# Trace-time cost model for DMAs, and the start condition of the differential-attention tasks in the mixer

A Trainium2 kernel in Tile, reviewed for correctness before it was run.

## The reference

~~~python
import math
import jax, jax.numpy as jnp
from jax import lax
import numpy as np
D_MODEL = 1024
BATCH = 1
SEQ = 256
DEPTH = 2
MEM_LEN = 256
SSM_WIDTH = D_MODEL // 2
SSM_GROUP = 16
SSM_GROUPS = SSM_WIDTH // SSM_GROUP
SSM_STATE = 64
DIFF_WIDTH = D_MODEL - SSM_WIDTH
DIFF_HEADS = 4
DIFF_V_DIM = DIFF_WIDTH // DIFF_HEADS
DIFF_QK_DIM = DIFF_V_DIM // 2
MIX_WIDTH = SSM_WIDTH + DIFF_WIDTH
IN_PROJ_WIDTH = SSM_WIDTH + 3 * DIFF_WIDTH
XATTN_HEADS = 4
XATTN_HEAD_DIM = D_MODEL // XATTN_HEADS
D_FF = ((8 * D_MODEL // 3 + 127) // 128) * 128
NUM_BUCKETS = 32
MAX_DISTANCE = 128
Q_BLOCK = 128
EPS = 1e-6
kernel_name = "hybrid_s5_diffattn_macaron_decoder"
def rms_norm(x, gain):
    x32 = x.astype(jnp.float32)
    y = x32 * lax.rsqrt(jnp.mean(x32 * x32, axis=-1, keepdims=True) + EPS)
    return (y * gain.astype(jnp.float32)).astype(x.dtype)
def swiglu(x, w_gate, w_up, w_down):
    return (jax.nn.silu(x @ w_gate) * (x @ w_up)) @ w_down
def rel_bucket(rel):
    n = jnp.maximum(rel, 0)
    max_exact = NUM_BUCKETS // 2
    n_f = jnp.maximum(n, 1).astype(jnp.float32)
    large = max_exact + (jnp.log(n_f / max_exact) / math.log(MAX_DISTANCE / max_exact)
                         * (NUM_BUCKETS - max_exact)).astype(jnp.int32)
    large = jnp.minimum(large, NUM_BUCKETS - 1)
    return jnp.where(n < max_exact, n, large)
def s5_scan(u, lam_re, lam_im, b_re, b_im, c_re, c_im, d, log_dt):
    f32 = jnp.float32
    u32 = u.astype(f32)
    lam = lax.complex(jnp.minimum(lam_re.astype(f32), -1e-4), lam_im.astype(f32))
    dt = jnp.exp(log_dt.astype(f32))[:, None]
    lam_bar = jnp.exp(lam * dt)
    b = lax.complex(b_re.astype(f32), b_im.astype(f32))
    b_bar = ((lam_bar - 1.0) / lam)[:, :, None] * b
    bu = jnp.einsum('gph,blgh->blgp', b_bar, u32.astype(jnp.complex64))
    a = jnp.broadcast_to(lam_bar, (1, u.shape[1]) + lam_bar.shape)
    def combine(e_i, e_j):
        a_i, b_i = e_i
        a_j, b_j = e_j
        return a_j * a_i, a_j * b_i + b_j
    _, states = lax.associative_scan(combine, (a, bu), axis=1)
    c = lax.complex(c_re.astype(f32), c_im.astype(f32))
    return jnp.real(jnp.einsum('ghp,blgp->blgh', c, states)) + d.astype(f32) * u32
def diff_attention(q, k, v, lam, rel_bias):
    f32 = jnp.float32
    B, L = q.shape[0], q.shape[1]
    nb = L // Q_BLOCK
    scale = DIFF_QK_DIM ** -0.5
    k32 = k.astype(f32)
    v32 = v.astype(f32)
    q_blocks = q.astype(f32).reshape(B, nb, Q_BLOCK, DIFF_HEADS, 2, DIFF_QK_DIM).transpose(1, 0, 2, 3, 4, 5)
    starts = jnp.arange(nb, dtype=jnp.int32) * Q_BLOCK
    k_pos = jnp.arange(L, dtype=jnp.int32)
    table = rel_bias.astype(f32)
    def block(args):
        qb, start = args
        rel = (start + jnp.arange(Q_BLOCK, dtype=jnp.int32))[:, None] - k_pos[None, :]
        bias = table[rel_bucket(rel)].transpose(2, 0, 1)
        s = jnp.einsum('bqhmd,bkhmd->bhmqk', qb, k32) * scale + bias[None, :, None]
        s = jnp.where(rel >= 0, s, -jnp.inf)
        p = jax.nn.softmax(s, axis=-1)
        a = p[:, :, 0] - lam * p[:, :, 1]
        return jnp.einsum('bhqk,bkhe->bqhe', a, v32)
    out = lax.map(block, (q_blocks, starts))
    return out.transpose(1, 0, 2, 3, 4).reshape(B, L, DIFF_HEADS, DIFF_V_DIM)
def hybrid_mixer(u, w_in, lam_re, lam_im, b_re, b_im, c_re, c_im, d, log_dt, w_glu, b_glu,
                 ssm_out_norm, lq1, lk1, lq2, lk2, subln, w_out, rel_bias, lam_init):
    f32 = jnp.float32
    B, L, _ = u.shape
    z = u @ w_in
    o0 = SSM_WIDTH
    ssm_in = z[..., :o0].reshape(B, L, SSM_GROUPS, SSM_GROUP)
    q = z[..., o0:o0 + DIFF_WIDTH].reshape(B, L, DIFF_HEADS, 2, DIFF_QK_DIM)
    k = z[..., o0 + DIFF_WIDTH:o0 + 2 * DIFF_WIDTH].reshape(B, L, DIFF_HEADS, 2, DIFF_QK_DIM)
    v = z[..., o0 + 2 * DIFF_WIDTH:].reshape(B, L, DIFF_HEADS, DIFF_V_DIM)
    y = s5_scan(ssm_in, lam_re, lam_im, b_re, b_im, c_re, c_im, d, log_dt).reshape(B, L, SSM_WIDTH)
    y = jax.nn.gelu(y).astype(u.dtype) @ w_glu + b_glu
    y_val, y_gate = jnp.split(y, 2, axis=-1)
    y_ssm = rms_norm(y_val * jax.nn.sigmoid(y_gate), ssm_out_norm)
    lam = (jnp.exp(jnp.sum(lq1.astype(f32) * lk1.astype(f32)))
           - jnp.exp(jnp.sum(lq2.astype(f32) * lk2.astype(f32))) + lam_init)
    o = diff_attention(q, k, v, lam, rel_bias)
    o = rms_norm(o, subln) * (1.0 - lam_init)
    y_attn = o.reshape(B, L, DIFF_WIDTH).astype(u.dtype)
    return jnp.concatenate([y_ssm.astype(u.dtype), y_attn], axis=-1) @ w_out
def memory_cross_attention(hq, m, wq, wkv, wo):
    f32 = jnp.float32
    B, L, _ = hq.shape
    q = (hq @ wq).reshape(B, L, XATTN_HEADS, XATTN_HEAD_DIM)
    kv = (m @ wkv).reshape(B, m.shape[1], 2, XATTN_HEADS, XATTN_HEAD_DIM)
    s = jnp.einsum('bqhd,bkhd->bhqk', q.astype(f32), kv[:, :, 0].astype(f32)) * XATTN_HEAD_DIM ** -0.5
    p = jax.nn.softmax(s, axis=-1)
    o = jnp.einsum('bhqk,bkhd->bqhd', p, kv[:, :, 1].astype(f32)).astype(hq.dtype)
    return o.reshape(B, L, D_MODEL) @ wo
def setup_inputs(seed: int = 0) -> dict:
    key = jax.random.key(seed)
    ks = jax.random.split(key, 40)
    f32 = jnp.float32
    def nrm(k, shape, scale):
        return jax.random.normal(k, shape, f32) * scale
    def gain(k, shape):
        return 1.0 + 0.01 * jax.random.normal(k, shape, f32)
    Lr, D, F, G, P, H = DEPTH, D_MODEL, D_FF, SSM_GROUPS, SSM_STATE, SSM_GROUP
    lam_im0 = jnp.broadcast_to(math.pi * jnp.arange(P, dtype=f32), (Lr, G, P))
    return {
        "x": nrm(ks[0], (BATCH, SEQ, D), 1.0),
        "mem": nrm(ks[1], (BATCH, MEM_LEN, D), 1.0),
        "rel_bias": nrm(ks[2], (NUM_BUCKETS, DIFF_HEADS), 0.5),
        "ffn1_norm": gain(ks[3], (Lr, D)),
        "ffn1_w_gate": nrm(ks[4], (Lr, D, F), D ** -0.5),
        "ffn1_w_up": nrm(ks[5], (Lr, D, F), D ** -0.5),
        "ffn1_w_down": nrm(ks[6], (Lr, F, D), F ** -0.5),
        "mix_norm": gain(ks[7], (Lr, D)),
        "w_in": nrm(ks[8], (Lr, D, IN_PROJ_WIDTH), D ** -0.5),
        "ssm_lambda_re": -0.5 + 0.01 * jax.random.normal(ks[9], (Lr, G, P), f32),
        "ssm_lambda_im": lam_im0 + 0.01 * jax.random.normal(ks[10], (Lr, G, P), f32),
        "ssm_b_re": nrm(ks[11], (Lr, G, P, H), (2.0 * H) ** -0.5),
        "ssm_b_im": nrm(ks[12], (Lr, G, P, H), (2.0 * H) ** -0.5),
        "ssm_c_re": nrm(ks[13], (Lr, G, H, P), (2.0 * P) ** -0.5),
        "ssm_c_im": nrm(ks[14], (Lr, G, H, P), (2.0 * P) ** -0.5),
        "ssm_d": nrm(ks[15], (Lr, G, H), 1.0),
        "ssm_log_dt": jax.random.uniform(ks[16], (Lr, G), f32, math.log(1e-3), math.log(1e-1)),
        "ssm_w_glu": nrm(ks[17], (Lr, SSM_WIDTH, 2 * SSM_WIDTH), SSM_WIDTH ** -0.5),
        "ssm_b_glu": nrm(ks[18], (Lr, 2 * SSM_WIDTH), 0.01),
        "ssm_out_norm": gain(ks[19], (Lr, SSM_WIDTH)),
        "diff_lambda_q1": nrm(ks[20], (Lr, DIFF_QK_DIM), 0.1),
        "diff_lambda_k1": nrm(ks[21], (Lr, DIFF_QK_DIM), 0.1),
        "diff_lambda_q2": nrm(ks[22], (Lr, DIFF_QK_DIM), 0.1),
        "diff_lambda_k2": nrm(ks[23], (Lr, DIFF_QK_DIM), 0.1),
        "diff_subln": gain(ks[24], (Lr, DIFF_V_DIM)),
        "w_out": nrm(ks[25], (Lr, MIX_WIDTH, D), MIX_WIDTH ** -0.5),
        "xattn_norm": gain(ks[26], (Lr, D)),
        "mem_norm": gain(ks[27], (Lr, D)),
        "xattn_wq": nrm(ks[28], (Lr, D, D), D ** -0.5),
        "xattn_wkv": nrm(ks[29], (Lr, D, 2 * D), D ** -0.5),
        "xattn_wo": nrm(ks[30], (Lr, D, D), D ** -0.5),
        "ffn2_norm": gain(ks[31], (Lr, D)),
        "ffn2_w_gate": nrm(ks[32], (Lr, D, F), D ** -0.5),
        "ffn2_w_up": nrm(ks[33], (Lr, D, F), D ** -0.5),
        "ffn2_w_down": nrm(ks[34], (Lr, F, D), F ** -0.5),
        "final_norm": gain(ks[35], (D,)),
    }
def reference(x, mem, rel_bias, ffn1_norm, ffn1_w_gate, ffn1_w_up, ffn1_w_down, mix_norm, w_in,
              ssm_lambda_re, ssm_lambda_im, ssm_b_re, ssm_b_im, ssm_c_re, ssm_c_im, ssm_d,
              ssm_log_dt, ssm_w_glu, ssm_b_glu, ssm_out_norm, diff_lambda_q1, diff_lambda_k1,
              diff_lambda_q2, diff_lambda_k2, diff_subln, w_out, xattn_norm, mem_norm, xattn_wq,
              xattn_wkv, xattn_wo, ffn2_norm, ffn2_w_gate, ffn2_w_up, ffn2_w_down, final_norm):
    h = x
    for l in range(DEPTH):
        lam_init = 0.8 - 0.6 * math.exp(-0.3 * l)
        h = h + 0.5 * swiglu(rms_norm(h, ffn1_norm[l]), ffn1_w_gate[l], ffn1_w_up[l], ffn1_w_down[l])
        h = h + hybrid_mixer(rms_norm(h, mix_norm[l]), w_in[l], ssm_lambda_re[l], ssm_lambda_im[l],
                             ssm_b_re[l], ssm_b_im[l], ssm_c_re[l], ssm_c_im[l], ssm_d[l],
                             ssm_log_dt[l], ssm_w_glu[l], ssm_b_glu[l], ssm_out_norm[l],
                             diff_lambda_q1[l], diff_lambda_k1[l], diff_lambda_q2[l],
                             diff_lambda_k2[l], diff_subln[l], w_out[l], rel_bias, lam_init)
        h = h + memory_cross_attention(rms_norm(h, xattn_norm[l]), rms_norm(mem, mem_norm[l]),
                                       xattn_wq[l], xattn_wkv[l], xattn_wo[l])
        h = h + 0.5 * swiglu(rms_norm(h, ffn2_norm[l]), ffn2_w_gate[l], ffn2_w_up[l], ffn2_w_down[l])
    return rms_norm(h, final_norm)
_drawn_inputs = setup_inputs
def setup_inputs(seed=0):
    import zlib
    import numpy as np
    out = dict(_drawn_inputs(seed))
    spreads = {}
    factors = {'ffn1_norm': 8.0,
     'mix_norm': 4.982,
     'ssm_lambda_re': 64.0,
     'ssm_b_glu': 4.767,
     'ssm_out_norm': 25.875,
     'diff_lambda_q1': 3.381,
     'diff_subln': 25.104,
     'xattn_norm': 8.0,
     'mem_norm': 8.0,
     'ffn2_norm': 8.0,
     'final_norm': 34.676}
    for name, (base, spread) in spreads.items():
        noise = np.random.default_rng([zlib.crc32(name.encode()), seed]).standard_normal(out[name].shape)
        drawn = base * np.exp(spread * noise) if base else spread * noise
        out[name] = __import__('jax').numpy.asarray(drawn.astype(out[name].dtype))
    for name, factor in factors.items():
        out[name] = (out[name] * factor).astype(out[name].dtype)
    return out
~~~

## The kernel before

This version passed the check below.

Parts that the change does not touch are left out, as marked.

~~~python
import heapq
import math
from contextlib import ExitStack, contextmanager
import numpy as np
import concourse.bass as bass
import concourse.tile as tile
from concourse import mybir
from concourse.masks import make_identity
F32 = mybir.dt.float32
F32R = mybir.dt.float32r
BF16 = mybir.dt.bfloat16
I32 = mybir.dt.int32
AF = mybir.ActivationFunctionType
ALU = mybir.AluOpType
AX = mybir.AxisListType
L = 2
D = 1024
T = 256
DFF = 2816
NCH = DFF // 256
EPS = 1e-6
NGAIN = 45
GOFF = {"ffn1": 0, "mix": 8, "xattn": 16, "mem": 24, "ffn2": 32, "ssm": 40, "sub": 44}
MAGIC = 12582912.0
NUM_BUCKETS = 32
MAX_DISTANCE = 128
NEG = -1.0e30
LAG = 2
N_RAW = 4
N_W = 5
N_S4 = 12
N_T5 = 3
LEAD = 4.0
STEP = 1.28
MARGIN = 0.2
BURST = 0.8
GAP = 0.01
WARM = (8, 6)
ACCW = 0.8
TPW = 0.3
MMW = 0.8
START = (22.0, 34.0)
# ... lines 43 to 72 left out
                plan.append((nm + "_dn", l, n, "B", None, 2 * LAG))
        def chunk(nm, c, norm, skew):
            for kp in range(4):
                plan.append((nm, l, 4 * c + kp, "A", (norm, l, 2 * kp), skew))
        ffn("ffn1")
        for c in range(4):
            chunk("w_in", c, "mix", 4 if c == 0 else 1)
        for c in range(3):
            chunk("wkv", c, "mem", 1)
        for k in range(4):
            plan.append(("w_glu", l, k, "B", None, 4))
        for k in (4, 5, 6, 7, 0, 1, 2, 3):
            plan.append(("w_out", l, k, "B", ("ssm", l, k) if k < 4 else ("sub", l, 0), 4))
        for c in range(2):
            chunk("wq", c, "xattn", 4 if c == 0 else 1)
        chunk("wkv", 3, "mem", 1)
        for k in range(8):
            plan.append(("wo", l, k, "B", None, 4))
        ffn("ffn2")
    need, at, i = [], 0.0, 0
    while i < len(plan):
        n = plan[i][5]
        need += [at + STEP * k for k in range(n)]
        at += 2 * STEP * n
        i += n
    return plan, need
class Task:
    def __init__(self, gen, now):
        self.gen, self.t, self.done, self.waiters = gen, now, False, []
        self.pe = -1.0
class Clock:
    def __init__(self, nc):
        self.nc = nc
        self.now = 0.0
        self.busy = {"act": 0.0, "dve": 0.0, "pool": 0.0}
        self.heap = []
        self.seq = 0
        self.main = Task(None, 0.0)
        self.cur = self.main
        self.table = None
    def spawn(self, gen, at=None):
        t = Task(gen, self.now if at is None else at)
        self.push(t, t.t)
        return t
    def push(self, task, wake):
        self.seq += 1
        heapq.heappush(self.heap, (wake, self.seq, task))
    def resume(self, task):
        prev, self.cur = self.cur, task
        try:
            w = next(task.gen)
        except StopIteration:
            task.done = True
            for x in task.waiters:
                x.t = max(x.t, task.t)
                self.push(x, max(self.now, task.t))
        else:
            if w is None:
                self.push(task, max(task.t + MARGIN, self.now))
            elif isinstance(w, Task):
                if w.done:
                    task.t = max(task.t, w.t)
                    self.push(task, max(self.now, task.t))
                else:
                    w.waiters.append(task)
            else:
                self.push(task, w)
        self.cur = prev
    @contextmanager
    def aside(self):
        t = self.cur.t
        yield
        self.cur.t = t
    def run_due(self):
        now = self.now
        while self.heap and self.heap[0][0] <= now and self.now - now < BURST:
            self.resume(heapq.heappop(self.heap)[2])
    def wait(self, *tasks):
        for task in tasks:
            while not task.done:
                wake, _, x = heapq.heappop(self.heap)
                self.now = max(self.now, wake)
                self.resume(x)
    def step_idle(self):
        wake, _, x = heapq.heappop(self.heap)
        self.now = max(self.now, wake)
        self.resume(x)
    def drain(self):
        while self.heap:
            wake, _, x = heapq.heappop(self.heap)
            self.now = max(self.now, wake)
            self.resume(x)
    def engine(self, e, cost):
        t = self.cur
        start = max(self.busy[e], t.t + 0.13)
        self.busy[e] = start + cost
        t.t = start + cost
    def pe(self, cost):
        t = self.cur
        if t is not self.main and t.t > t.pe:
            self.now = max(self.now, t.t + 0.13)
        self.now += cost
        t.t = t.pe = max(t.t, self.now)
def width(ap):
    n = 1
    for s in ap.shape[1:]:
        n *= s
    return n
class Vector:
    def __init__(self, clock):
        self.c, self.e = clock, clock.nc.vector
    def _run(self, name, n, rate, *a, **k):
        r = getattr(self.e, name)(*a, **k)
        self.c.engine("dve", n * rate + 0.07)
        return r
    def tensor_tensor(self, out, *a, **k):
        return self._run("tensor_tensor", width(out), 1.04e-3, out, *a, **k)
    def scalar_tensor_tensor(self, out, *a, **k):
        return self._run("scalar_tensor_tensor", width(out), 1.04e-3, out, *a, **k)
    def tensor_tensor_scan(self, out, *a, **k):
        return self._run("tensor_tensor_scan", width(out), 1.04e-3, out, *a, **k)
    def tensor_scalar(self, out, *a, **k):
        return self._run("tensor_scalar", width(out), 0.52e-3, out, *a, **k)
    def tensor_copy(self, out, *a, **k):
        return self._run("tensor_copy", width(out), 0.52e-3, out, *a, **k)
    def memset(self, out, *a, **k):
        return self._run("memset", width(out), 0.3e-3, out, *a, **k)
    def reciprocal(self, out, *a, **k):
        return self._run("reciprocal", width(out), 1.04e-3, out, *a, **k)
    def tensor_reduce(self, out, in_, **k):
        return self._run("tensor_reduce", width(in_), 1.04e-3, out, in_, **k)
class Scalar:
    def __init__(self, clock):
        self.c, self.e = clock, clock.nc.scalar
    def activation(self, out, in_, func, **k):
        r = self.e.activation(out, in_, func, **k)
        cost = width(in_) * 0.833e-3 + 0.095 + (0.093 if k.get("accum_out") is not None else 0.0)
        if func not in (AF.Copy, AF.Square) and func != self.c.table:
            self.c.table = func
            cost += 1.28
        self.c.engine("act", cost)
        return r
    def dma_start(self, *a, **k):
        r = self.e.dma_start(*a, **k)
        self.c.engine("act", 0.05)
        self.c.cur.t += 2.2
        return r
class Pool:
    def __init__(self, clock):
        self.c, self.e = clock, clock.nc.gpsimd
    def __getattr__(self, name):
        f = getattr(self.e, name)
        def g(out, *a, **k):
            r = f(out, *a, **k)
            if name == "dma_start":
                self.c.engine("pool", 1.0)
                self.c.cur.t += 2.5
            else:
                self.c.engine("pool", width(out) * 2.2e-3 + 0.2)
            return r
        return g
class Tensor:
    def __init__(self, clock):
        self.c, self.e = clock, clock.nc.tensor
    def matmul(self, out, lhsT, rhs, **k):
        r = self.e.matmul(out, lhsT, rhs, **k)
        n = width(out)
        cost = n / 2400.0 + 0.0025
        if lhsT.dtype == F32:
            cost *= 4
            if lhsT.shape[0] <= 64:
                cost /= 2
        self.c.pe(max(cost, 0.027))
        return r
    def transpose(self, out, in_, ident):
        r = self.e.transpose(out, in_, ident)
        self.c.pe(0.109)
        return r
class Trunk:
    def __init__(self, ctx, tc, io):
        self.tc, self.io = tc, io
        self.c = Clock(tc.nc)
        self.v, self.a, self.g, self.p = Vector(self.c), Scalar(self.c), Pool(self.c), Tensor(self.c)
        P = lambda name, bufs, **kw: ctx.enter_context(tc.tile_pool(name=name, bufs=bufs, **kw))
        self.const = P("const", 1)
        self.xp = P("xp", 2)
        self.rawp = P("raw", N_RAW)
        self.hip = P("hi", N_W)
        self.lop = P("lo", N_W)
        self.tab = P("tab", 1)
        self.s4 = P("s4", N_S4)
        self.zp = P("zp", 4)
        self.gp = P("gp", 2)
        self.tp5 = P("tp5", N_T5)
        self.jp = P("jp", 1)
        self.sm = P("sm", 4)
        self.sp1 = P("sp1", 1)
        self.acc = P("acc", 4, space=bass.MemoryType.PSUM)
        self.mm = P("mm", 2, space=bass.MemoryType.PSUM)
        self.tp = P("tp", 2, space=bass.MemoryType.PSUM)
        self.dram = P("dram", 1, space=bass.MemoryType.DRAM)
        self.plan, self.need = stream_plan()
        self.main = 0.0
        self.upos = self.nload = self.nsplit = self.nfree = 0
        self.raw, self.w = {}, {}
        self.stream = Task(None, 0.0)
        self.nacc = self.nmm = 0
        self.accfree = [0.0, 0.0]
        self.mmfree = [0.0, 0.0]
        self.tpfree, self.tpown = [0.0, 0.0], {}
    def s4t(self, shape, dt=F32, name="s4"):
        return self.s4.tile(shape, dt, tag="s4", name=name)
    def t5t(self, name):
        return self.tp5.tile([128, 512], F32, tag="t5", name=name)
    def small(self, n, name):
        return self.sm.tile([128, n], F32, tag=f"{name}{n}", name=name)
    def tpt(self):
        p = self.tp.tile([128, 512], F32, tag="tp", name="tp")
        self.tpown[id(p)] = (p, len(self.tpfree))
        self.tpfree.append(math.inf)
        return p
    def tp_done(self, p):
        self.tpfree[self.tpown.pop(id(p))[1]] = self.c.cur.t
    def tp_wait(self):
        while self.tpfree[-2] + TPW > self.c.now:
            yield max(self.c.now + 0.01, min(self.tpfree[-2] + TPW, self.c.now + 0.3))
    def mmt(self):
        c = self.c
        while self.nmm >= 2 or (c.heap and c.heap[0][0] + MMW <= self.mmfree[0] > c.now + MMW):
            c.step_idle()
        self.mmfree.pop(0)
        self.nmm += 1
        return self.mm.tile([128, 512], F32, tag="mm", name="mm")
    def acct(self):
        assert self.nacc < 2
        self.nacc += 1
        self.accfree.pop(0)
        return [self.acc.tile([128, 512], F32, tag="acc", name="acc") for _ in range(2)]
    def acc_done(self):
        self.nacc -= 1
        self.accfree.append(self.c.cur.t)
    def mm_done(self):
        self.nmm -= 1
        self.mmfree.append(self.c.cur.t)
    def acc_wait(self):
        while self.nacc >= 2 or self.accfree[0] + ACCW > self.c.now:
            yield self.c.now + 0.25 if self.nacc >= 2 else self.accfree[0] + ACCW
    def acc_main(self):
        while self.nacc >= 2:
            self.c.step_idle()
        return self.acct()
    def xt(self):
        return [self.xp.tile([128, 8, 128], F32R, tag=k, name=k) for k in ("xh", "xl")]
    def copy(self, out, in_, scale=1.0):
        self.a.activation(out, in_, AF.Copy, scale=scale)
    def split(self, hi, lo, src):
        self.a.activation(hi, src, AF.Copy)
        self.v.tensor_tensor(lo, src, hi.bitcast(F32), op=ALU.subtract)
    def rstd(self, r, ssq, n, wd):
        self.g.tensor_scalar(r, ssq, 1.0 / wd, EPS, op0=ALU.mult, op1=ALU.add)
        self.g.tensor_tensor(r, r, self.mhalf[:, 0:n], op=ALU.pow)
    def square_sum(self, src, acc):
        j = self.jp.tile([128, 1024], BF16, tag="junk", name="junk")
        self.a.activation(j[:, 0:width(src)], src, AF.Square, accum_out=acc)
    def transpose4(self, src, cols):
        p = self.tpt()
        for i, c in enumerate(cols):
            self.p.transpose(p[:, 128 * i:128 * i + 128], src[:, c:c + 128], self.ident)
        return p
    def fork(self, *gens):
        return [self.c.spawn(g, self.c.cur.t) for g in gens]
    def feed(self, least=-1):
        c = self.c
        prev, c.cur = c.cur, self.stream
        n = len(self.plan)
        while self.nsplit < 2 * n:
            u, q = divmod(self.nsplit, 2)
            if u >= self.nfree + N_W or (u > least and self.need[u] + q * STEP / 2 > self.main + LEAD):
                break
            self.split_next()
        c.cur = prev
    def split_next(self):
        u, q = divmod(self.nsplit, 2)
        self.load_to(u + 1)
        self.split_unit(u, q)
        self.nsplit += 1
        self.load_to(u + N_RAW + q)
    def load_to(self, m):
        while self.nload < min(m, len(self.plan)):
            r = self.rawp.tile([128, 1024], F32, tag="raw", name="raw")
            self.tc.nc.sync.dma_start(r, self.io["wst"][self.nload])
            self.raw[self.nload] = r
            self.nload += 1
    def split_unit(self, i, q):
        kind, gain = self.plan[i][3:5]
        if q == 0:
            hi = self.hip.tile([128, 1024], F32R, tag="hi", name="whi")
            lo = self.lop.tile([128, 1024], F32R, tag="lo", name="wlo")
            self.w[i] = [hi, lo, 0.0, 0.0]
        hi, lo = self.w[i][:2]
        s = slice(512 * q, 512 * q + 512)
        r = self.raw[i]
# ... lines 375 to 446 left out
    def opening(self, evac):
# ... lines 448 to 460 left out
        def stat(t):
            c.cur = Task(None, c.now)
            self.row_stat(t)
            c.cur = c.main
        z = self.s4t([128, 256], F32R, name="zero")
        self.v.memset(z.bitcast(F32), 0.0)
# ... lines 467 to 521 left out
    def prep(self, t, acc, coef):
        h = self.h[t]
        t0 = []
        for n in range(2):
            s = slice(512 * n, 512 * n + 512)
            self.v.scalar_tensor_tensor(h[:, s], acc[n], coef, h[:, s], op0=ALU.mult, op1=ALU.add)
            t0.append(self.c.cur.t)
        self.acc_done()
        x = self.xt()
        for n in range(2):
            self.c.cur.t = t0[n]
            yield
            yield from self.tp_wait()
# ... lines 535 to 541 left out
    def row_stat(self, t):
# ... lines 543 to 545 left out
        self.rstd(self.r[t], ssq, 1, D)
        self.rt[t] = self.c.cur.t
    def final(self, t, acc, coef):
        h = self.h[t]
# ... lines 550 to 585 left out
    def ffn(self, nm, preps, tail):
# ... lines 587 to 589 left out
        def evac(j):
            def f(t, ps):
                c = self.c
                if j:
                    yield tasks[j - 1][t]
                c.cur.t = max(c.cur.t, self.rt[t])
                sg = self.gp.tile([128, 256], F32, tag="sg", name="sg")
                g = self.gp.tile([128, 256], F32, tag="g", name="g")
# ... lines 598 to 640 left out
    def exp_acc(self, out, x, n):
        v = self.v
        k, r, q = (self.sp1.tile([128, n], F32, tag=f"e{i}{n}", name="ex") for i in "krq")
        e = self.sp1.tile([128, n], I32, tag=f"ei{n}", name="ei")
# ... lines 645 to 664 left out
    def ssm_tables(self, l, tb):
        v, a, g, io = self.v, self.a, self.g, self.io
        t16 = lambda nm: self.sp1.tile([128, 16], F32, tag="p_" + nm, name=nm)
# ... lines 668 to 677 left out
        p = self.sp1.tile([128, 3, 16], F32, tag="sp", name="sp")
# ... lines 679 to 684 left out
        dc = self.sp1.tile([128, 16], F32, tag="dc", name="dc")
# ... lines 686 to 714 left out
        cs_t = self.tab.tile([128, 2, 1024], F32, tag="tC", name="rot")
        d_t = self.tab.tile([128, 2, 1024], F32, tag="tD", name="dt")
# ... lines 717 to 738 left out
        pw = self.sp1.tile([128, 2, 16, 5], F32, tag="pw", name="pw")
# ... lines 740 to 747 left out
        pr = self.sp1.tile([128, 2, 16, 4], F32, tag="pr", name="pr")
# ... lines 749 to 751 left out
        f = self.sp1.tile([128, 2, 16], F32, tag="fz", name="fz")
# ... lines 753 to 779 left out
        vt = self.tab.tile([128, 16, 2, 64], F32, tag="tA", name="VT")
# ... lines 781 to 793 left out
        w = self.tab.tile([128, 2, 16, 5, 16], F32, tag="tB", name="W")
# ... lines 795 to 841 left out
    def mixer(self, l, preps, tb, tables, tail):
        v, c = self.v, self.c
        vt = w = cs = dtt = None
        qk = []
        vz = [None, None]
        st = {}
        mx = [None, None]
        def z_copy(ps, t):
            c.cur.t = max(c.cur.t, self.rt[t])
            z = self.zp.tile([128, 512], F32, tag="z", name="z")
            self.copy(z, ps, scale=self.r[t])
            self.mm_done()
            return z
        def ssm_evac(t, ps):
            if t == 0:
                st["uq"] = self.s4t([128, 4, 256], name="uq")
            z = z_copy(ps, t)
            for gh in range(2):
                r0 = gh * 64 + t * 32
                self.a.dma_start(st["uq"][r0:r0 + 32], z[:, gh * 256:gh * 256 + 256])
            return
            yield
        def qk_evac(i):
            def f(t, ps):
                if i:
                    yield qt[t]
                if t == 0:
                    qk.append(self.s4t([128, 4, 256], name="qkT"))
                z = z_copy(ps, t)
                yield
                yield from self.tp_wait()
                p = self.transpose4(z, [0, 128, 256, 384])
                self.copy(qk[i][:, :, t * 128:t * 128 + 128], p.rearrange("p (a b) -> p a b", a=4))
                self.tp_done(p)
            return f
        def v_evac(t, ps):
            yield kt[t]
            vz[t] = z_copy(ps, t)
        def ssm_states(z_tasks):
            yield z_tasks[0]
            yield z_tasks[1]
            for x in tables:
                yield x
            vt, w, cs, dtt = tb["vt"], tb["w"], tb["cs"], tb["dtt"]
            uq = st["uq"]
            up = self.s4t([128, 16, 4, 16], name="up")
            self.copy(up.rearrange("p g j h -> p j g h"), uq.rearrange("p j (g h) -> p j g h", h=16))
            yield
            upf = up.rearrange("p g j h -> p (g j h)")
            u_t = st["u"] = self.s4t([128, 1024], name="U")
            for b in range(2):
                yield from self.tp_wait()
                p = self.transpose4(upf, [512 * b + 128 * k for k in range(4)])
                self.copy(u_t[:, 512 * b:512 * b + 512], p)
                self.tp_done(p)
            yield
            yield from self.acc_wait()
            RI = [self.acct(), self.acct()]
            for ri in range(2):
                for gh in range(2):
                    yield c.now + GAP
                    for pp in range(8):
                        m = 8 * gh + pp
                        for e in range(2):
                            s = slice(64 * e, 64 * e + 64)
                            self.p.matmul(RI[ri][gh][s, 64 * pp:64 * pp + 64], vt[s, m, ri, :],
                                          u_t[s, 128 * pp + 64 * gh:128 * pp + 64 * gh + 64], start=True, stop=True)
            yield
            C, S, Dk = cs[:, 0, :], cs[:, 1, :], dtt[:, 0, :]
            p1, p2, p3 = (self.s4t([128, 1024], name="p") for _ in range(3))
            tt = lambda o, x, y, op: v.tensor_tensor(o, x, y, op=op)
            def rot(o, src, by):
                for gh in range(2):
                    z = slice(512 * gh, 512 * gh + 512)
                    tt(o[:, z], src[gh], by[:, z], ALU.mult)
            R, I = RI
            rot(p1, R, C)
            rot(p2, I, S)
            yield
            rot(p3, I, C)
            self.acc_done()
            tt(p1, p1, p2, ALU.add)
            yield
            rot(p2, R, S)
            self.acc_done()
            n = 1023
            y_i = self.s4t([128, 1024], name="p")
            tt(p3, p3, p2, ALU.subtract)
            yield
            y_r = p2
            for o, x in ((y_r, p1), (y_i, p3)):
                v.tensor_tensor_scan(o[:, 1:1024], Dk[:, 0:n], x[:, 0:n], 0.0, ALU.mult, ALU.add)
                v.memset(o.rearrange("p (m c) -> p m c", c=64)[:, :, 0], 0.0)
            yield
            xr, xi = p1, y_r
            v.memset(xr[:, 0:1], 0.0)
            s1 = slice(1, 1024)
            tt(xr[:, s1], y_r[:, s1], C[:, 0:n], ALU.mult)
            tt(p3[:, s1], y_i[:, s1], S[:, 0:n], ALU.mult)
            yield
            tt(y_r[:, s1], y_r[:, s1], S[:, 0:n], ALU.mult)
            tt(xr[:, s1], xr[:, s1], p3[:, s1], ALU.subtract)
            yield
            tt(y_i[:, s1], y_i[:, s1], C[:, 0:n], ALU.mult)
            tt(xi[:, s1], y_r[:, s1], y_i[:, s1], ALU.add)
            st["x"] = (xr, xi)
        def ssm_out(states):
            yield states
            w, dtt = tb["w"], tb["dtt"]
            u_t = st["u"]
            xr, xi = st["x"]
            yield from self.acc_wait()
            yp = self.acct()
            tm = dtt[:, 1, :].rearrange("p (m x) -> p m x", m=16)
            for pp in range(8):
                yield c.now + GAP
                for part in range(3):
                    for gh in range(2):
                        m = 8 * gh + pp
                        for e in range(2):
                            s = slice(64 * e, 64 * e + 64)
                            o = yp[e][64 * gh:64 * gh + 64, 64 * pp:64 * pp + 64]
                            if part == 0:
                                x, y = u_t[s, 128 * pp + 64 * gh:128 * pp + 64 * gh + 64], tm[s, m, :]
                            else:
                                x = (xr, xi)[part - 1][s, 64 * m:64 * m + 64]
                                y = w[s, part - 1, m, 1:5, :].rearrange("p k h -> p (k h)")
                            self.p.matmul(o, x, y, start=part == 0, stop=part == 2)
            yg = self.s4t([128, 4, 8, 2, 16], name="yg")
            for e in range(2):
                self.a.activation(yg[:, :, :, e, :].rearrange("p i g h -> p g i h"),
                                  yp[e].rearrange("p (g i h) -> p g i h", g=8, i=4), AF.Gelu_apprx_tanh)
            self.acc_done()
            yield
            yt = st["y"] = [self.s4t([128, 4, 256], F32R, name="yT") for _ in range(2)]
            ygf = yg.rearrange("p i g e h -> p (i g e h)")
            for pb in range(2):
                yield from self.tp_wait()
                p = self.transpose4(ygf, [256 * i + 128 * pb for i in range(4)])
                pv = p.rearrange("p (i g c) -> p i g c", i=4, g=2)
                o = [x.rearrange("p (g b) (c i) -> p b i g c", b=2, i=4)[:, pb] for x in yt]
                self.split(o[0], o[1], pv)
                self.tp_done(p)
        def attn(t, deps, vdeps):
            for d in deps:
                yield d
            qT, kT = qk
            W = 128 * (t + 1)
            aT = self.s4t([128, 4, 2, 128], name="aT")
            b0 = 128 * (1 - t)
            for hp in range(2):
                yield from self.acc_wait()
                s = self.acct()
                for hh in range(2):
                    if hh and t:
                        yield c.now + GAP
                    for m in range(2):
                        r = slice(64 * m, 64 * m + 64)
                        self.p.matmul(s[m][:, hh * W:hh * W + W], qT[r, 2 * hp + hh, t * 128:t * 128 + 128],
                                      kT[r, 2 * hp + hh, 0:W], start=True, stop=True)
                sb = self.s4t([128, 2, 2, W], name="sb")
                yield
                for m in range(2):
                    v.scalar_tensor_tensor(sb[:, m], s[m][:, 0:2 * W].rearrange("p (a b) -> p a b", a=2), 0.125,
                                           self.bias[:, 2 * hp:2 * hp + 2, b0:b0 + W], op0=ALU.mult, op1=ALU.add)
                self.acc_done()
                yield
                nm, sums = self.small(4, "nm"), self.small(4, "sums")
                v.tensor_reduce(nm, sb.rearrange("p m a b -> p (m a) b"), axis=AX.X, op=ALU.max, negate=True)
                yield
                for m in range(2):
                    for hh in range(2):
                        q = 2 * m + hh
                        self.a.activation(sb[:, m, hh, :], sb[:, m, hh, :], AF.Exp, bias=nm[:, q:q + 1], accum_out=sums[:, q:q + 1])
                yield
                v.reciprocal(sums, sums)
                v.tensor_scalar(sums[:, 2:4], sums[:, 2:4], self.nlam[:, l:l + 1], None, op0=ALU.mult)
                for hh in range(2):
                    v.tensor_scalar(sb[:, 1, hh, :], sb[:, 1, hh, :], sums[:, 2 + hh:3 + hh], None, op0=ALU.mult)
                    v.scalar_tensor_tensor(sb[:, 0, hh, :], sb[:, 0, hh, :], sums[:, hh:hh + 1], sb[:, 1, hh, :],
                                           op0=ALU.mult, op1=ALU.add)
                yield
                yield from self.tp_wait()
                p = self.tpt()
                for hh in range(2):
                    for kb in range(t + 1):
                        o = (hh * (t + 1) + kb) * 128
                        self.p.transpose(p[:, o:o + 128], sb[:, 0, hh, kb * 128:kb * 128 + 128], self.ident)
                self.copy(aT[:, 2 * hp:2 * hp + 2, 0:t + 1, :],
                          p[:, 0:256 * (t + 1)].rearrange("p (a b c) -> p a b c", a=2, b=t + 1))
                self.tp_done(p)
            yield
            while len(vdeps) < 2:
                yield c.now + 0.5
            for d in vdeps:
                yield d
            yield from self.tp_wait()
            o = self.tpt()
            for h in range(4):
                if t and h == 2:
                    yield c.now + GAP
                for kb in range(t + 1):
                    self.p.matmul(o[:, h * 128:h * 128 + 128], aT[:, h, kb, :], vz[kb][:, h * 128:h * 128 + 128],
                                  start=kb == 0, stop=kb == t)
            on = self.t5t("on")
            self.copy(on, o)
            self.tp_done(o)
            ssq, r = self.small(4, "ssq"), self.small(4, "rstd")
            for h in range(4):
                self.square_sum(on[:, h * 128:h * 128 + 128], ssq[:, h:h + 1])
            self.rstd(r, ssq, 4, 128)
            yield
            o4 = on.rearrange("p (a b) -> p a b", a=4)
            v.tensor_tensor(o4, o4, r.unsqueeze(2).to_broadcast([128, 4, 128]), op=ALU.mult)
            yield
            if mx[t] is None:
                mx[t] = self.xt()
            yield from self.tp_wait()
            p = self.transpose4(on, [0, 128, 256, 384])
            o = [b[:, 4:8, :].rearrange("p a b -> p (a b)") for b in mx[t]]
            self.split(o[0], o[1], p)
            self.tp_done(p)
        def key_evac(ch, after):
            def f(t, ps):
                if ch == 1:
                    for x in after:
                        yield x
                z = self.zp.tile([128, 512], F32, tag="z", name="z")
                self.copy(z, ps, scale=self.rmem[t])
                self.mm_done()
                yield
                for x in after:
                    yield x
                if t == 0:
                    if ch == 0:
                        k = self.tab.tile([128, 2, 4, 256], F32R, tag="tA", name="kTm")
                        self.kT.append([k[:, 0], k[:, 1]])
                    else:
                        self.kT.append([self.s4t([128, 4, 256], F32R, name="kTm") for _ in range(2)])
                yield from self.tp_wait()
                p = self.transpose4(z, [0, 128, 256, 384])
                o = [x[:, :, t * 128:t * 128 + 128] for x in self.kT[ch]]
                self.split(o[0], o[1], p.rearrange("p (a b) -> p a b", a=4))
                self.tp_done(p)
            return f
        def glu_out(t, acc):
            if t == 0:
                st["bg"] = self.s4t([128, 1024], name="bglu")
                with c.aside():
                    self.g.dma_start(st["bg"], self.io["b_glu"][l:l + 1, :].to_broadcast([128, 1024]))
            bg = st["bg"]
            gt, vl = self.t5t("gt"), self.t5t("vl")
            v.tensor_tensor(gt, acc[1], bg[:, 512:1024], op=ALU.add)
            v.tensor_tensor(vl, acc[0], bg[:, 0:512], op=ALU.add)
            self.acc_done()
            yield
            self.a.activation(gt, gt, AF.Sigmoid)
            yield
            v.tensor_tensor(vl, vl, gt, op=ALU.mult)
            yield
            ssq, r = self.small(1, "ssq"), self.small(1, "rstd")
            self.square_sum(vl, ssq)
            self.rstd(r, ssq, 1, 512)
            yield
            v.tensor_scalar(vl, vl, r, None, op0=ALU.mult)
            yield
            yield from self.tp_wait()
            p = self.transpose4(vl, [0, 128, 256, 384])
            o = [b[:, 0:4, :].rearrange("p a b -> p (a b)") for b in mx[t]]
            self.split(o[0], o[1], p)
            self.tp_done(p)
        self.kT = []
        zt = self.project("w_in", self.x, ssm_evac, preps)
        states = c.spawn(ssm_states(zt))
        qt = self.project("w_in", self.x, qk_evac(0))
        kt = self.project("w_in", self.x, qk_evac(1))
        vk = []
        at = [c.spawn(attn(t, qt + kt, vk)) for t in range(2)]
        vk += self.project("w_in", self.x, v_evac)
        ys = c.spawn(ssm_out(states))
        ktm = self.project("wkv", self.mx, key_evac(0, [states]))
        ktm = ktm + self.project("wkv", self.mx, key_evac(1, ktm))
        self.ktasks = ktm
        self.vv = [None, None]
        self.vtasks = self.project("wkv", self.mx, self.val_evac(0, "tC", [states]))
        c.wait(ys)
        accs = [self.acc_main(), self.acc_main()]
        yt = st["y"]
        go = self.blocks("w_glu", accs, lambda t, k: (yt[0][:, k, t * 128:t * 128 + 128], yt[1][:, k, t * 128:t * 128 + 128]),
                         4, True, True, glu_out)
        c.run_due()
        c.wait(*at)
# ... lines 1134 to 1137 left out
    def val_evac(self, ch, tag, after):
        def f(t, ps):
            for x in after:
                yield x
            if t == 0:
                self.vv[ch] = self.tab.tile([128, 2, 2, 512], F32R, tag=tag, name="vc")
# ... lines 1144 to 1148 left out
    def cross(self, l, preps, tail):
        v, c = self.v, self.c
        q = [self.tab.tile([128, 8, 256], F32R, tag=k, name="qTc") for k in ("tB", "tD")]
        def q_evac(ch):
            def f(t, ps):
                c.cur.t = max(c.cur.t, self.rt[t])
                z = self.zp.tile([128, 512], F32, tag="z", name="z")
                self.copy(z, ps, scale=self.r[t])
# ... lines 1157 to 1251 left out
    def setup(self):
        nc, io, c = self.tc.nc, self.io, self.const
        g = self.g
        self.gains = c.tile([128, L * NGAIN], F32, name="gains")
        self.h = [c.tile([128, 1024], F32, name=f"h{t}") for t in range(2)]
        nc.scalar.dma_start(self.gains, io["gains"])
        lo, hi = slice(0, 512), slice(512, 1024)
        self.raw = {u: self.rawp.tile([128, 1024], F32, tag="raw", name="raw") for u in range(2)}
# ... lines 1260 to 1271 left out
        self.ident = c.tile([128, 128], F32, name="ident")
        make_identity(nc, self.ident)
        self.mhalf = c.tile([128, 4], F32, name="mhalf")
        g.memset(self.mhalf, -0.5)
        self.halfpi = c.tile([128, 1], F32, name="halfpi")
        g.memset(self.halfpi, math.pi / 2)
        self.cst = c.tile([128, 144], F32, name="cst")
        self.nlam = c.tile([128, L], F32, name="nlam")
        self.bias = c.tile([128, 4, 256], F32, name="bias")
# ... lines 1281 to 1290 left out
    def setup_bias(self):
        g, io = self.g, self.io
        tbl = self.sp1.tile([33, 4], F32, tag="tbl", name="tbl")
# ... lines 1294 to 1297 left out
        scr = self.dram.tile([128, 4, 384], F32, name="scr")
# ... lines 1299 to 1326 left out
    def setup_mem(self, t):
# ... lines 1328 to 1330 left out
        ssq = self.const.tile([128, 1], F32, name=f"ssqm{t}")
        r = self.rmem[t] = self.const.tile([128, 1], F32, name=f"rmem{t}")
# ... lines 1333 to 1335 left out
        x = self.mx[t] = [self.const.tile([128, 8, 128], F32R, name=f"mem{k}{t}") for k in range(2)]
# ... lines 1337 to 1415 left out
def kernel(**inputs):
# ... lines 1417 to 1420 left out
    for name, a in lay_out(inputs).items():
        arrays[f"in_{name}"] = a
        io[name] = nc.dram_tensor(f"in_{name}", a.shape, mybir.dt.from_np(a.dtype), kind="ExternalInput").ap()
    io["out"] = nc.dram_tensor("out_h", (T, D), F32, kind="ExternalOutput").ap()
# ... lines 1425 to 1429 left out
~~~

## The change

The trace-time clock that decides the order in which instructions are emitted now charges more latency to DMAs issued from the scalar and GpSimd queues, so that work depending on a load is not placed too early. Each differential-attention task also waits for the SSM state task before it starts. The state computation therefore gets its two PSUM accumulator pairs and the Vector engine without competition from attention. Attention then fills the time while the memory key and value projections run.

~~~diff
--- before.py
+++ after.py
@@ -214,9 +214,9 @@
         return r
     def dma_start(self, *a, **k):
         r = self.e.dma_start(*a, **k)
         self.c.engine("act", 0.05)
-        self.c.cur.t += 2.2
+        self.c.cur.t += 4.7
         return r
 class Pool:
     def __init__(self, clock):
         self.c, self.e = clock, clock.nc.gpsimd
@@ -225,9 +225,9 @@
         def g(out, *a, **k):
             r = f(out, *a, **k)
             if name == "dma_start":
                 self.c.engine("pool", 1.0)
-                self.c.cur.t += 2.5
+                self.c.cur.t += 4.5
             else:
                 self.c.engine("pool", width(out) * 2.2e-3 + 0.2)
             return r
         return g
@@ -984,8 +984,9 @@
                 self.tp_done(p)
         def attn(t, deps, vdeps):
             for d in deps:
                 yield d
+            yield states
             qT, kT = qk
             W = 128 * (t + 1)
             aT = self.s4t([128, 4, 2, 128], name="aT")
             b0 = 128 * (1 - t)
~~~

## The check

The check is the build for the chip, then a run in the instruction-level simulator with its race detector on. The run must end, and the outputs must be finite and agree with the reference within bounds. The ways it can end:

A. it passes
B. a data race: two accesses to the same memory (SBUF, PSUM or DRAM) that nothing orders, a PSUM bank conflict among them
C. a semaphore race: a wait that different increments can meet, or an increment or clear that is not ordered with a wait and can change what the wait sees
D. deadlock or hang: instructions wait on each other for ever, whether the build finds the cycle, the simulator stops, or the run times out
E. NaN or inf turns up in an output or on the way
F. wrong values: finite, but they differ from the reference by more than the check allows
G. a read of memory that was never written or still holds another tile's data, or an access out of bounds
H. the build refuses the kernel: no space, an operand or instruction that the hardware rules do not allow, or a check of the builder such as low-precision accumulation
I. the chip stops the program with an error

## The review, before the run

**What the edit can affect.** `c.cur.t += 4.7` and `c.cur.t += 4.5` are host-side numbers. They change emission order, not operands. Tile derives the waits from that order, so the exposure is host-task cycles, slot counts in the new order, and Python state read before it is set.

**Task cycles.** `attn` now waits on `states`. `ssm_states` waits only on `z_tasks` and `tables`, never on attention. `key_evac(0)`, `val_evac` and `ssm_out` already wait on `states`. The name resolves to the mixer local, which is assigned before `at` is spawned. There is no cycle.

**PSUM acc (4 banks, `nacc` ≤ 2).** `ssm_states` calls `acc_wait` and then takes two pairs: `RI = [self.acct(), self.acct()]`. `acc_wait` only proves `nacc < 2`, so an attention task holding one pair would trip `assert self.nacc < 2`. Later DMA times move `states` toward the point where attention used to start. The new `yield states` closes that. Main takes its pairs only after `c.wait(ys)`. After `states`, `attn` and `ssm_out` take one pair each with no yield between the wait and the take.

**PSUM groups.** In `yp`, each (e, gh) region finishes parts 0, 1, 2 before the next `pp` sets `start`. A start clears bits over the bank and the written quadrants (the Trainium skill, "PSUM — Partial Sum Buffer"), so sequential groups are safe. This code is unchanged.

**s4 (12 slots).** After `states`, U, xr, xi and two qkT are live, which is 5. Two aT and two sb make 9, and two kTm of chunk 1 make 11. `yg` comes after the `ssm_out` matmuls, when U, xr and xi are dead: 8 + yg + two yT = 11. With yg dead, `bglu` makes 11 again. The limit holds.

**zp (4).** The two `vz` tiles now live until late attention. `key_evac(0)` adds two. `key_evac(1)` waits for those tasks before it allocates, so the peak is 4. The value chunk finishes a projection later, about 10 us.

**xp, tab, tp, sm.** `mx[t]` takes the xh/xl slots after the w_in matmuls are emitted. tA and tC are reused only after `states`. tB and tD are needed by `ssm_out` and are reused in `cross`. `tp_wait` gates both tp banks. Two attention tasks use at most two of the four slots per small tag.

**Least trusted: attention against `glu_out`.** `glu_out` iterates `mx[t]` with no None test, and only `attn` sets it. `t5` has 3 slots: `on` needs one per attention task, and `gt` and `vl` need two per half. If both `on` tiles met gt0 and vl0, or one met vl0, gt1 and vl1, a fourth live tile would deadlock the build. Only emission timing prevents this, because `c.wait(*at)` comes after the glu blocks.

Numbers for that window, with a unit at 2 × 1.28 us:
- `states` has about 16 us of DVE work on an engine roughly half taken by weight splitting. It should end near the end of the first wkv chunk.
- Main then has two wkv chunks (20.5 us), the first glu half (5.1 us) and about 15 us of side PE work, so `glu_out(0)` starts about 40 us later. If `states` is late enough that chunk 1 is already waiting in PSUM, this falls to about 31 us.
- `attn(1)` needs about 13 us per head pair with contention plus a tail of about 9 us, or 35 to 38 us. `attn(0)` is shorter.
- `glu_out(0)` reads `mx[0]` about 6 us after it starts. `glu_out(1)` starts about 5 us after the first half and reads `mx[1]` later still.
- One late `on` beside gt0 and vl0 is still 3 tiles.

The margin is positive but not large, and the split code is not shown.

**Inputs ready in order.** The bias and memory setup have the whole first FFN, about 170 us, before first use. A few extra microseconds per DMA do not reach it. `bglu` is loaded under `c.aside()`, so its latency does not move `glu_out`.

**Numerics.** Operands, dtypes and accumulation order within each tile are unchanged.

Chances: A 0.80, B 0.01, C 0.01, D 0.07, E 0.01, F 0.02, G 0.02, H 0.05, I 0.01.

Forecast: A

## The result

The version deadlocked.

~~~text
DeadlockException: Deadlock detected!
Tile vl_3376 (needed by I-3378, InstTensorTensor from kernel.py::185) is waiting for a slot of tag 't5' of pool 'tp5' (bufs=3); all of that tag's slots are held by gt_3375, on_3350, vl_3273.
Tile raw_3427 (needed by I-3428, InstDMACopy from kernel.py::363) is waiting for a slot of tag 'raw' (without tag= or offset=, a tile's tag is its name) of pool 'raw' (bufs=4); all of that tag's slots are held by raw_3237, raw_3317, raw_3331, raw_3369.
If the tiles on a line above must be live at the same time, raise bufs= for their tag or give some of them another tag.
  line 1426, in kernel: with tile.TileContext(nc) as tc:
~~~

## The repair

A later version passed the same check. Against the failing version:

~~~diff
--- before.py
+++ after.py
@@ -979,19 +979,18 @@
                 yield from self.tp_wait()
                 p = self.transpose4(ygf, [256 * i + 128 * pb for i in range(4)])
                 pv = p.rearrange("p (i g c) -> p i g c", i=4, g=2)
                 o = [x.rearrange("p (g b) (c i) -> p b i g c", b=2, i=4)[:, pb] for x in yt]
                 self.split(o[0], o[1], pv)
                 self.tp_done(p)
         def attn(t, deps, vdeps):
             for d in deps:
                 yield d
-            yield states
             qT, kT = qk
             W = 128 * (t + 1)
             aT = self.s4t([128, 4, 2, 128], name="aT")
             b0 = 128 * (1 - t)
             for hp in range(2):
                 yield from self.acc_wait()
                 s = self.acct()
                 for hh in range(2):
                     if hh and t:
~~~

## Why

The fault is the added `yield states` at the head of `attn`, together with two things the edit leaves alone. Tag `t5` has three slots (`N_T5 = 3`). `c.wait(*at)` stands after the `w_glu` call to `self.blocks(...)`, so nothing makes the attention tasks finish before `glu_out` starts.

Before the edit, attention could start once `qt + kt` were done. Now it also waits for the whole of `ssm_states`, including its Vector chain of rotations and scans. Attention therefore runs later. In this build one `on` tile was first requested between the two `glu_out` calls.

The tool's numbers give the code order: `vl_3273`, `on_3350`, `gt_3375`, `vl_3376`. Each `glu_out` call makes one `vl`. The two `vl` numbers are 103 apart, too close for different layers, and t = 0 must come first because it loads `bg`. So `vl_3273` belongs to `glu_out(0)`, and `gt_3375` and `vl_3376` belong to `glu_out(1)`.

The slot count follows. gt of `glu_out(0)` is not among the holders, so its slot had been given back. The three slots then hold `vl_3273`, `on_3350` and `gt_3375`, and `vl_3376` is the fourth.

- `gt_3375` cannot be released first. Its last reader is `v.tensor_tensor(vl, vl, gt, op=ALU.mult)`, which comes after the first write of `vl_3376` and needs that tile.
- `vl_3273` and `on_3350` are each read last by `transpose4`, behind a Vector instruction: `v.tensor_scalar(vl, vl, r, ...)` and the multiply of `o4`. The build stopped with both still held and with no other slot wait reported on a compute engine. The reading that fits is that this remaining work was emitted after I-3378, and the Vector engine stood at I-3378. That step is inferred; the schedule is not printed.

The `raw` line fits as a consequence. With `self.load_to(u + N_RAW + q)`, a load that reuses a unit's slot is emitted just after that unit's second split. `raw_3427` comes after I-3378 in code order, and so, very probably, does the split that would free `raw_3237`. If that split uses the Vector engine, as `split` does, it is stuck as well; most of `split_unit` is left out.

The repair deletes `yield states` and nothing else. It keeps `4.7` and `4.5`, so those DMA costs alone do not deadlock. Without the line, attention can start earlier, and the build passes. Emission order is fixed at trace time, so that build really is free of the cycle. The structure is unchanged, however: three slots remain, and `c.wait(*at)` still follows the glu blocks. Another timing change can bring the fault back. Moving `c.wait(*at)` ahead of the line that sets `accs` would keep `on` out of the glu window; between that line and `self.blocks("w_glu", ...)` it could spin at trace time, because `acc_wait` needs `nacc` below 2. Raising `N_T5` to 4, if space allows, would hold the four tiles listed here, but not both `on` tiles beside `vl` of the first half and `gt` and `vl` of the second. Neither was run.

Not settled:
- Whether `on_3350` is from t = 0 or t = 1, and in which layer.
- How far `attn` had come when main took its accumulators. `accs = [self.acc_main(), self.acc_main()]` makes `nacc` 2, so a head pair not yet begun waits in `acc_wait` until `glu_out(0)` calls `acc_done`, which is after the first write of `vl_3273`. That would put `on` after `vl_3273`, but the printed run does not show whether it happened.
- Whether `yield states` would deadlock with the old DMA costs; not run.

## On a chip

No program reaches the chip, because the cycle is found when the kernel is built. The objection is real and not mere strictness: the three slots cannot hold four live tiles in the emitted order, and the Trainium skill ("Debugging Trainium Hangs") names an unsatisfiable set of dependencies as a cause of hangs. This rests on the tool message, the code and that page; no chip run is shown.

## The review in hindsight

The review found the exact mechanism and then set it aside on a time estimate, with D at 0.07. It wrote that if "one met vl0, gt1 and vl1, a fourth live tile would deadlock the build", and that is the tool's list. It also saw that "Only emission timing prevents this, because `c.wait(*at)` comes after the glu blocks."

The wrong step was to close this with a time estimate: "The margin is positive but not large", with `glu_out(0)` starting at 31 to 40 us and `glu_out(1)` about 5 us later, against 35 to 38 us for `attn(1)`. Its own ranges overlap, so they close nothing. "One late `on` beside gt0 and vl0 is still 3 tiles" looked at the first half only and stopped before gt1 and vl1 arrive.

The estimate also left out a hold that is visible in the code. Main takes both accumulator pairs before the glu blocks, and `acc_wait` blocks attention while `self.nacc >= 2`. Any head pair not begun by then must wait for `glu_out(0)`. The review said only that main takes its pairs "after `c.wait(ys)`" and did not ask what this does to attention, which the edit had just made later. No dependency kept `on` out of the glu window, and the edit moved `on` toward it, so D deserved far more than 0.07.

## What to carry to other kernels

When a change delays a task, list every tag that the task shares with whatever now runs beside it, and count live tiles against `bufs` in the new emission order. A limit kept only by estimated timing is not enforced: look for the wait that enforces it, and treat overlapping estimates as an open fault. Count through the last tile of the neighbouring task, its second half included, and check whether a resource the neighbour holds, here the accumulator pairs, pushes the delayed task into that window.
